# A change to a kernel

A Trainium2 kernel in raw Bass for eight cores. Each change is traced through the code before it is run; then its result is given, and at the end why.

## The inputs

From the reference program:

~~~python
D_MODEL = 1024
BATCH = 8
SEQ = 4096
DEPTH = 1
MIX_W = D_MODEL
FOX_W = MIX_W // 2
LRU_W = MIX_W - FOX_W
FOX_HEADS = 8
FOX_HD = FOX_W // FOX_HEADS
LRU_BLOCKS = 8
LRU_BW = LRU_W // LRU_BLOCKS
LRU_C = 8.0
CONV_K = 4
D_FF = 4 * D_MODEL
Q_BLOCK = 128
LN_EPS = 1e-5
DN_ALPHA = (2.0 * DEPTH) ** 0.25
DN_BETA = (8.0 * DEPTH) ** -0.25
Q_OFF = 0
K_OFF = Q_OFF + FOX_W
V_OFF = K_OFF + FOX_W
LX_OFF = V_OFF + FOX_W
LG_OFF = LX_OFF + LRU_W
FG_OFF = LG_OFF + LRU_W
IN_COLS = FG_OFF + FOX_HEADS
def setup_inputs(seed: int = 0) -> dict:
    key = jax.random.key(seed)
    ks = iter(jax.random.split(key, 32))
    f32 = jnp.float32
    def nrm(shape, scale):
        return jax.random.normal(next(ks), shape, f32) * scale
    d_in, d_ff = D_MODEL ** -0.5, D_FF ** -0.5
    x = jax.random.normal(next(ks), (BATCH, SEQ, D_MODEL), f32)
    w_in = nrm((DEPTH, D_MODEL, IN_COLS), d_in)
    w_in = w_in.at[:, :, V_OFF:V_OFF + FOX_W].multiply(DN_BETA)
    a0 = jax.random.uniform(next(ks), (DEPTH, LRU_W), f32, 0.9, 0.999)
    p = a0 ** (1.0 / LRU_C)
    lru_lambda = jnp.log(p) - jnp.log1p(-p)
    return {
        "x": x,
        "ffn1_w_gate": nrm((DEPTH, D_MODEL, D_FF), d_in),
        "ffn1_w_up": nrm((DEPTH, D_MODEL, D_FF), d_in),
        "ffn1_w_down": nrm((DEPTH, D_FF, D_MODEL), d_ff * DN_BETA),
        "ln1_g": 1.0 + nrm((DEPTH, D_MODEL), 0.02),
        "ln1_b": nrm((DEPTH, D_MODEL), 0.02),
        "w_in": w_in,
        "b_forget": 3.0 + nrm((DEPTH, FOX_HEADS), 0.1),
        "conv_w": nrm((DEPTH, CONV_K, LRU_W), CONV_K ** -0.5),
        "conv_b": nrm((DEPTH, LRU_W), 0.02),
        "rg_wa": nrm((DEPTH, LRU_BLOCKS, LRU_BW, LRU_BW), LRU_BW ** -0.5),
        "rg_ba": nrm((DEPTH, LRU_BLOCKS, LRU_BW), 0.02),
        "rg_wx": nrm((DEPTH, LRU_BLOCKS, LRU_BW, LRU_BW), LRU_BW ** -0.5),
        "rg_bx": nrm((DEPTH, LRU_BLOCKS, LRU_BW), 0.02),
        "lru_lambda": lru_lambda,
        "w_out": nrm((DEPTH, MIX_W, D_MODEL), (MIX_W ** -0.5) * DN_BETA),
        "ln2_g": 1.0 + nrm((DEPTH, D_MODEL), 0.02),
        "ln2_b": nrm((DEPTH, D_MODEL), 0.02),
        "ffn2_w_gate": nrm((DEPTH, D_MODEL, D_FF), d_in),
        "ffn2_w_up": nrm((DEPTH, D_MODEL, D_FF), d_in),
        "ffn2_w_down": nrm((DEPTH, D_FF, D_MODEL), d_ff * DN_BETA),
        "ln3_g": 1.0 + nrm((DEPTH, D_MODEL), 0.02),
        "ln3_b": nrm((DEPTH, D_MODEL), 0.02),
    }
~~~

## The kernel

This version passes the check below. Parts that the changes do not touch are left out, as marked.

~~~python
import collections
import math
import numpy as np
from contextlib import ExitStack
import concourse.bass as bass
import concourse.mybir as mybir
from concourse.bass_utils import run_bass_kernel_spmd
F32 = mybir.dt.float32
BF16 = mybir.dt.bfloat16
AF = mybir.ActivationFunctionType
ALU = mybir.AluOpType
D = 1024
S = 4096
DFF = 4096
T = 512
NT = S // T
NCH = S // 128
IN_COLS = 2568
ALPHA = 2.0 ** 0.25
LN_EPS = 1e-5
EPS_P = LN_EPS / (ALPHA * ALPHA)
C_FFN = 0.25 / ALPHA
C_MIX = 1.0 / ALPHA
NSLOT = 6
# ... lines 25 to 31 stand in the diff
    def din(name, shape):
        return nc.dram_tensor(name, list(shape), F32, kind="ExternalInput").ap()
    x_d = din("x", [S, D])
    xT_d = din("xT", [D, S])
    lng_d = [din("ln1_g", [1, D]), din("ln2_g", [1, D]), din("ln3_g", [1, D])]
    lnb_d = [din("ln1_b", [1, D]), din("ln2_b", [1, D]), din("ln3_b", [1, D])]
    wtl_d = din("w_tiles", [110, 128, 2048])
    wfg_d = din("w_fg", [128, 64])
    bf_d = din("b_forget", [1, 8])
    smallp_d = din("smallp", [128, 32])
    wa_d = din("rg_wa", [1, 8, 64, 64])
    wx_d = din("rg_wx", [1, 8, 64, 64])
    out_d = nc.dram_tensor("out", [S, D], F32, kind="ExternalOutput").ap()
    scr = nc.dram_tensor("wscr", [110, 128, 2048], BF16, kind="Internal").ap()
    def sb(name, shape, dt=F32):
        return stack.enter_context(nc.sbuf_tensor(name, list(shape), dt))
    def sem(name):
        return stack.enter_context(nc.semaphore(name))
    kT = sb("kT", [128, 4, S], BF16)
    Vf = sb("Vf", [128, VW], BF16)
    ws = sb("ws", [128, NSLOT, 2048], BF16)
    xres = sb("xres", [128, 2, 4, D])
    xT = sb("xTs", [128, 2, 8, T], BF16)
    hT = sb("hT", [128, 16, T], BF16)
    hT1 = Vf[:, 0:8192].rearrange("p (b n) -> p b n", b=16)
    qT = sb("qT", [128, 4, T], BF16)
    gel = sb("gel", [128, 4, T])
    lxu = sb("lxu", [128, 4 * (T + 3)])
    lx = lxu[:].rearrange("p (c n) -> p c n", c=4)
    lxu16 = lxu[:].bitcast(BF16)
    Pt = lxu16[:, 0:2048].rearrange("p (w e n) -> p w e n", w=2, e=2)
    foxT = lxu16[:, 2048:4096].rearrange("p (c n) -> p c n", c=4)
    wtmp = lxu[:, 0:1024].rearrange("p (w c n) -> p w c n", w=2, c=4)
    lruT = sb("lruT", [128, 4, T], BF16)
    lnp = sb("lnp", [128, 2, D])
    sg = sb("sg", [128, 2, T])
    xb = sg[:].rearrange("p a n -> p (a n)").bitcast(BF16).rearrange("p (w n) -> p w n", w=2)
    Ov = sb("Ov", [128, T])
    rs = sb("rs", [128, T])
    lru_u = Ov
    lru_r = rs
    lru_s = sb("lru_s", [128, T])
    lru_u16 = lru_s[:].bitcast(BF16)[:, 0:T]
    lru_g = sb("lru_g", [128, T])
# ... lines 76 to 81 stand in the diff
    wfg32 = sb("wfg32", [128, 8, 8])
    wfg = sb("wfg", [128, 8, 8], BF16)
    cumT = sb("cumT", [128, NCH, 8])
    biasT = sb("biasT", [128, NCH, 8])
    refbc = sb("refbc", [128, 8])
    smallp = sb("smallp_sb", [128, 32])
    lamc = sb("lamc", [128, 16])
    bfb = sb("bfb", [128, 8])
    fgz = sb("fgz", [128, 4, 8])
    fge = sb("fge", [128, 4, 8])
    fgs = sb("fgs", [128, 4, 8])
    state = sb("state", [128, 4])
    halo = sb("halo", [128, 4, 3])
    stat6 = sb("stat6", [128, 2, 4, 12])
    mv = sb("mv", [128, 2, 4, 2])
    rstd = sb("rstd", [128, 4])
    expo = sb("expo", [128, 1])
    pbig = stack.enter_context(nc.psum_tensor("pbig", [128, 8, 512], F32))
    def bank(b):
        return pbig[:, b, :]
# ... lines 102 to 112 stand in the diff
    s_c0 = sem("s_c0")
    s_const = sem("s_const")
    s_par = sem("s_par")
    s_zero = sem("s_zero")
    s_wcast = sem("s_wcast")
    s_lam = sem("s_lam")
    s_lamc = sem("s_lamc")
    s_stg = [sem("s_stg%d" % k) for k in range(NSTG)]
    s_cast = [sem("s_cast_dve"), sem("s_cast_act"), sem("s_cast_pool")]
    s_scr = [sem("s_scr%d" % k) for k in range(NSLOT)]
    s_ws = [sem("s_ws%d" % k) for k in range(NSLOT)]
    s_x0 = [[sem("s_x0_%d%d" % (p, h)) for h in range(2)] for p in range(2)]
    s_x = [sem("s_x%d" % p) for p in range(2)]
    s_ost = [sem("s_ost%d" % p) for p in range(2)]
    s_lnp = sem("s_lnp")
    s_g = sem("s_g")
    s_u = sem("s_u")
    s_dn = sem("s_dn")
    s_wdone = sem("s_wdone")
    s_wod = sem("s_wod")
# ... lines 133 to 139 left out
    s_y = sem("s_y")
    s_yo = sem("s_yo")
    s_stat = sem("s_stat")
    s_mv = sem("s_mv")
    s_ve2 = sem("s_ve2")
    s_rstd = sem("s_rstd")
    s_t1 = sem("s_t1")
    s_ln = sem("s_ln")
    s_xb = sem("s_xb")
    s_xt = sem("s_xt")
    s_ve = sem("s_ve")
    s_wd = sem("s_wd")
    s_fga = sem("s_fga")
    s_fge = sem("s_fge")
    s_fgl = sem("s_fgl")
    s_cum = sem("s_cum")
    s_bias = sem("s_bias")
    s_s = sem("s_s")
    s_p = sem("s_p")
    s_msk = sem("s_msk")
# ... lines 160 to 165 stand in the diff
    s_hs = sem("s_hs")
    s_cv = sem("s_cv")
    s_u16 = sem("s_u16")
    s_ga = sem("s_ga")
    s_ge = sem("s_ge")
    s_ae = sem("s_ae")
    s_gu = sem("s_gu")
    s_mx = sem("s_mx")
    s_sq = sem("s_sq")
    s_bt = sem("s_bt")
    s_sc = sem("s_sc")
    s_sta = sem("s_sta")
    s_lru = sem("s_lru")
    NPAR = 19 * 16
    def ford(k, i):
        if k == 0:
            return 0 if i == 0 else 2 * i - 1
        return 15 if i == 7 else 2 * i + 2
    def pj_wide(i, w):
        return 22 * i + (6 + w if w < 8 else 7 + w)
# ... lines 186 to 236 left out
    for i in range(NT - 1):
# ... lines 238 to 307 left out
    WG = [w_groups(pt) for pt in range(NT)]
    def wbank(pt, kind, idx):
        return (4 + WG[pt].index((kind, idx))) % 8
    def wait_evac(eng, pt, kind, idx):
        if kind == "t1":
            eng.wait_ge(s_xt, tp(1, pt, idx) + 1)
        elif kind == "t2":
            eng.wait_ge(s_xt, tp(2, pt - 1, idx) + 1)
        elif kind == "v":
            eng.wait_ge(s_ve, 4 * pt + idx + 1)
        elif kind == "fg":
            eng.wait_ge(s_fga, pt + 1)
        elif kind == "cum":
            eng.wait_ge(s_cum, 2 * pt + 2)
        else:
            eng.wait_ge(s_wd, 16 * pt + idx + 1)
    def wait_wfree(eng, pt, b):
        g = WG[pt]
        p = max(q for q in range(len(g)) if (4 + q) % 8 == b)
        wait_evac(eng, pt, *g[p])
    NJ = [4 * i + 4 for i in range(NT)]
    NU = [4 * n for n in NJ]
    U0 = [sum(NU[:i]) for i in range(NT)]
    A_START = [64 if i in (0, 7) else 2 for i in range(NT)]
# ... lines 332 to 337 stand in the diff
        u = (c + 1) * NJ[i]
        return UT[i][u] if u < NU[i] else FLUSH[i]
    def lru_t0(ph, i, c):
        return 16 * c if ph == "A" else (56, 72, 152, 168)[c]
    def lru_tile(ph, i):
        if ph == "A":
            return i if i in (0, 7) else None
        return i + 1 if i <= 5 else None
    def ln3_tile(ph, i):
        if ph == "A" and 1 <= i <= 6:
            return i - 1, 1
        if ph == "F" and i == 7:
            return 6, 40
        return None, 0
    def chunk_at(mh, r):
        return (mh + r // 4 if r < 64 else mh + 16 + (r - 64) // 4) if r % 4 == 0 else None
    def cast_ahead(eng, e_no, n, op):
        for m in range(0, LA + 1) if n == 0 else range(n + LA, n + LA + 1):
            if m >= NSEQ or new_of[m] < 0 or new_of[m] % 3 != e_no:
                continue
# ... lines 358 to 364 left out
    def tensor_program(pe):
# ... lines 366 to 368 left out
                pe.wait_ge(s_cast[o % 3], o // 3 + 1)
            else:
                pe.wait_ge(s_ws[m % NSLOT], 16 * ld_cnt[m])
            return m % NSLOT
        def qk(i, u):
            c, j = divmod(u, NJ[i])
            w = U0[i] + u
            if u == 0:
                pe.wait_ge(s_wd, 16 * i + 16)
                pe.wait_ge(s_ge, 8 * i + 8)
            else:
                pe.wait_ge(s_p, 2 * w)
            c0 = max(j - 4 * i, 0) * 128
            for e in range(2):
                p = slice(64 * e, 64 * e + 64)
                pe.matmul(bank(4 + e)[:, c0:T], lhsT=kT[p, c, j * 128:(j + 1) * 128], rhs=qT[p, c, c0:T],
                          start=True, stop=True).then_inc(s_s, 1)
        def pv(i, u):
            c, j = divmod(u, NJ[i])
            w = U0[i] + u
# ... lines 389 to 408 stand in the diff
            if c == 0:
                if i == 0:
                    pe.wait_ge(s_wcast, 3)
                wait_wfree(pe, i, 4)
                wait_wfree(pe, i, 5)
            else:
                pe.wait_ge(s_ge, 2 * g)
            pe.wait_ge(s_u16, g + 1)
            pe.matmul(bank(4), lhsT=wabd[:, c, :], rhs=lru_u16, start=True, stop=True).then_inc(s_ga, 1)
            pe.matmul(bank(5), lhsT=wxbd[:, c, :], rhs=lru_u16, start=True, stop=True).then_inc(s_ga, 1)
        def side(ph, i, t):
            li = lru_tile(ph, i)
            if li is not None:
                for c in range(4):
                    if t == lru_t0(ph, i, c) + 7:
                        lru_gates(li, c)
            if ph == "A":
                for u in units_at(i, t):
                    qk(i, u)
                    if u > 0:
# ... lines 429 to 431 left out
        def ffn(k, i, ph, pi):
# ... lines 433 to 446 left out
            for half in halves(k, i):
                mh = BASE["f", k, i, half]
                for r in range(96):
                    if ph is not None:
                        side(ph, pi, t)
                    if r < 64:
# ... lines 453 to 462 left out
                        for d4 in range(4):
# ... lines 464 to 469 left out
                            ins = pe.matmul(bank(b), lhsT=ws[:, sl, dc * 256 + (fc % 2) * 128:dc * 256 + (fc % 2 + 1) * 128],
                                            rhs=xT[:, par, dc, :], start=dc == 0, stop=dc == 7)
                        if q == 1:
                            ins.then_inc(s_g, 1)
                        elif q == 3:
                            ins.then_inc(s_u, 1)
                    else:
# ... lines 477 to 485 left out
                        for fcl in range(4):
                            fc = 4 * q + fcl
                            ins = pe.matmul(bank(tc), lhsT=hT[:, fc, tc * 128:(tc + 1) * 128],
                                            rhs=ws[:, sl, fcl * 512:(fcl + 1) * 512], start=fc == 0, stop=fc == 15)
                        if q == 3:
                            ins.then_inc(s_dn, 1)
                        elif tc == 3:
                            ins.then_inc(s_wdone, 1)
                    t += 1
        def ffn_both():
            for s_ix in range(32):
# ... lines 497 to 500 left out
                for up in range(2):
                    sl = weight(2 * (fc // 2) + up)
                    for dc in range(8):
                        if s_ix in (0, 2) and up == 0 and dc % 4 == 0:
                            pe.wait_ge(s_x0[tile][dc // 4], 16)
                        ins = pe.matmul(bank(bg + up), lhsT=ws[:, sl, dc * 256 + (fc % 2) * 128:dc * 256 + (fc % 2 + 1) * 128],
                                        rhs=xT[:, tile, dc, :], start=dc == 0, stop=dc == 7)
                    ins.then_inc(s_u if up else s_g, 1)
            for dh in range(2):
                for q in range(4):
                    sl = weight(16 + 4 * dh + q)
                    for tile in range(2):
                        for tc in range(4):
# ... lines 514 to 518 left out
                            for fcl in range(4):
                                fc = 4 * q + fcl
                                ins = pe.matmul(bank(b), lhsT=(hT1 if tile else hT)[:, fc, tc * 128:(tc + 1) * 128],
                                                rhs=ws[:, sl, fcl * 512:(fcl + 1) * 512], start=fc == 0, stop=fc == 15)
                            if q == 3:
                                ins.then_inc(s_dn, 1)
                            elif tile == 1 and tc == 3:
                                ins.then_inc(s_wdone, 1)
        def transposes(st, i, tc, b):
            o = tp(st, i, tc)
            pe.wait_ge(s_const, 1)
            pe.wait_ge(s_xb, o + 1)
            for dc in range(8):
                ins = pe.transpose(out=bank16(b)[:, dc * 128:(dc + 1) * 128], in_=xb[:, o % 2, dc * 128:(dc + 1) * 128],
                                   identity=identb[:])
            ins.then_inc(s_tp, 1)
        def out_proj(i):
            m = BASE["out", i]
            for dh in range(2):
                for cb in range(2):
                    sl = weight(m + 2 * dh + cb)
                    for tc in range(4):
                        b = 4 * (1 - dh) + tc
                        if cb == 0:
                            if dh == 0 and tc == 0:
# ... lines 544 to 551 stand in the diff
                        else:
                            pe.wait_ge(s_fox, 4 * i + 4)
                        for ml in range(4):
                            mc = 4 * (1 - cb) + ml
                            ins = pe.matmul(bank(b), lhsT=mixT(mc)[:, tc * 128:(tc + 1) * 128],
                                            rhs=ws[:, sl, ml * 512:(ml + 1) * 512], start=cb == 0 and ml == 0,
                                            stop=cb == 1 and ml == 3)
                        if cb == 1:
                            ins.then_inc(s_wo, 1)
                    if cb == 0:
                        ins.then_inc(s_wod, 1)
                    if cb == 0 and dh == 1 and i < 7:
                        for tc in range(2):
                            pe.wait_ge(s_yo, 8 * i + tc + 1)
                            transposes(1, i + 1, tc, 4 + tc)
        def projection(pt):
            m = BASE["in", pt]
            par = pt % 2
            for p, (kind, idx) in enumerate(WG[pt]):
                b = (4 + p) % 8
                if pt > 0 and p < 2:
# ... lines 573 to 581 left out
                if kind == "t1":
                    transposes(1, pt, idx, b)
                elif kind == "t2":
                    transposes(2, pt - 1, idx, b)
                elif kind == "v":
                    pe.wait_ge(s_xt, tp(1, pt, idx) + 1)
                    for dc in range(8):
                        sl = weight(m + dc // 4)
                        ins = pe.matmul(bank(b), lhsT=xT[:, par, dc, idx * 128:(idx + 1) * 128],
                                        rhs=ws[:, sl, (dc % 4) * 512:(dc % 4 + 1) * 512], start=dc == 0, stop=dc == 7)
                        if idx == 3 and dc == 3:
                            ins.then_inc(s_v0, 1)
                    ins.then_inc(s_pj, 1)
                elif kind == "fg":
                    if pt == 0:
                        pe.wait_ge(s_wcast, 1)
                    for tc in range(4):
                        for dc in range(8):
                            ins = pe.matmul(bank(b)[:, tc * 8:(tc + 1) * 8], lhsT=xT[:, par, dc, tc * 128:(tc + 1) * 128],
                                            rhs=wfg[:, dc, :], start=dc == 0, stop=dc == 7)
                    ins.then_inc(s_pj, 1)
                elif kind == "cum":
                    pe.wait_ge(s_fgl, pt + 1)
                    cums = bank(b)[:, 0:32].rearrange("p (t h) -> p t h", t=4)
                    cref = bank(b)[:, 32:40]
                    pe.matmul(cums, lhsT=tri[:], rhs=fgs[:], start=True, stop=False)
                    for t1 in range(3):
                        pe.matmul(cums[:, t1 + 1:4, :], lhsT=ones[:],
                                  rhs=fgs[:, t1, :].unsqueeze(1).to_broadcast([128, 3 - t1, 8]), start=False, stop=pt == 0 and t1 == 2)
                    if pt > 0:
                        pe.wait_ge(s_cum, 2 * pt)
                        pe.matmul(cums, lhsT=e127[:], rhs=cumT[:, 4 * pt - 1, :].unsqueeze(1).to_broadcast([128, 4, 8]),
                                  start=False, stop=True)
                    pe.matmul(cref, lhsT=ones[:], rhs=fgs[:, 0, :], start=True, stop=False)
                    ins = pe.matmul(cref, lhsT=ones[:], rhs=fgs[:, 1, :], start=False, stop=pt == 0)
                    if pt > 0:
                        ins = pe.matmul(cref, lhsT=e127[:], rhs=cumT[:, 4 * pt - 1, :], start=False, stop=True)
                    ins.then_inc(s_pj, 1)
                else:
                    sl = weight(m + 2 + idx // 2)
                    for dc in range(8):
                        ins = pe.matmul(bank(b), lhsT=ws[:, sl, dc * 256 + (idx % 2) * 128:dc * 256 + (idx % 2 + 1) * 128],
                                        rhs=xT[:, par, dc, :], start=dc == 0, stop=dc == 7)
                    ins.then_inc(s_pj, 1)
# ... lines 626 to 628 left out
        for i in range(NT):
# ... lines 630 to 637 left out
                out_proj(7)
                for tc in range(4):
                    pe.wait_ge(s_yo, 8 * 7 + tc + 1)
                    transposes(2, 7, tc, 4 + tc)
                ffn(1, 7, "F", 7)
    def scalar_program(act):
        def cast(n):
            cast_ahead(act, 1, n, act.copy)
        def exps(i, u):
            c, j = divmod(u, NJ[i])
            w = U0[i] + u
            if u == 0:
                act.wait_ge(s_bias, i + 1)
                act.wait_ge(s_lru, 4 * i + 4)
                act.wait_ge(s_hs, 4 * i + 4)
            c0 = max(j - 4 * i, 0) * 128
            for e in range(2):
                act.wait_ge(s_s, 2 * w + e + 1)
                act.activation(out=Pt[:, w % 2, e, c0:T], in_=bank(4 + e)[:, c0:T], func=AF.Exp, scale=0.125,
                               bias=biasT[:, j, 2 * c + e:2 * c + e + 1]).then_inc(s_p, 1)
# ... lines 658 to 664 stand in the diff
                act.wait_ge(s_lamc, 3)
            act.wait_ge(s_ga, 2 * g + 1)
            act.wait_ge(s_sc, g)
            act.activation(out=lru_r[:], in_=bank(4), func=AF.Tanh, scale=0.5, bias=lamc[:, 8 + c:9 + c]).then_inc(s_ge, 1)
            act.wait_ge(s_ga, 2 * g + 2)
            act.wait_ge(s_lru, g)
            act.activation(out=lru_g[:], in_=bank(5), func=AF.Tanh, scale=0.5, bias=lamc[:, 12 + c:13 + c]).then_inc(s_ge, 1)
            act.wait_ge(s_ge, 2 * g + 1)
            act.activation(out=lru_s[:], in_=lru_r[:], func=AF.Exp, scale=lamc[:, 4 + c:5 + c],
                           bias=lamc[:, 4 + c:5 + c]).then_inc(s_ae, 1)
            act.wait_ge(s_ae, 2 * g + 1)
            act.activation(out=lru_r[:], in_=lru_r[:], func=AF.Exp, scale=lamc[:, c:c + 1],
                           bias=lamc[:, c:c + 1]).then_inc(s_ae, 1)
        def lru_root(i, c):
            g = 4 * i + c
            act.wait_ge(s_mx, g + 1)
            act.activation(out=lru_s[:], in_=lru_s[:], func=AF.Sqrt, bias=1.0, scale=1.0).then_inc(s_sq, 1)
        def side(ph, i, t):
            li = lru_tile(ph, i)
            if li is not None:
# ... lines 685 to 689 left out
            if ph == "A":
                for u in units_at(i, t):
                    exps(i, u)
                for c in range(4):
                    if t == pair_end(i, c):
                        out_copy(i, c)
        def ffn(k, i, ph, pi):
            f = ford(k, i)
            t = 0
            for half in halves(k, i):
                for r in range(96):
# ... lines 701 to 705 left out
                    if r < 64 and r % 4 == 1:
                        fc = r // 4
                        act.wait_ge(s_g, EB[f, half] + fc + 1)
                        act.activation(out=sg[:, fc % 2, :], in_=bank(2 * (fc % 2)), func=AF.Tanh, scale=0.5).then_inc(s_th, 1)
                    t += 1
        def ffn_both():
            for s_ix in range(32):
                if s_ix % 2 == 0:
                    cast(s_ix // 2)
                act.wait_ge(s_g, s_ix + 1)
                if s_ix >= 2:
                    act.wait_ge(s_h, s_ix - 1)
                act.activation(out=sg[:, s_ix % 2, :], in_=bank(2 * (s_ix % 4)), func=AF.Tanh, scale=0.5).then_inc(s_th, 1)
            for n in range(16, 24):
                cast(n)
        def evac_t(st, i, tc, b):
            act.wait_ge(s_tp, tp(st, i, tc) + 1)
            act.copy(out=xT[:, i % 2, :, tc * 128:(tc + 1) * 128],
                     in_=bank16(b).rearrange("p (d n) -> p d n", d=8)).then_inc(s_xt, 1)
        def projection(pt):
            m = BASE["in", pt]
            for p, (kind, idx) in enumerate(WG[pt]):
                b = (4 + p) % 8
                if kind == "t1":
                    if idx < 2:
                        cast(m + idx)
                    evac_t(1, pt, idx, b)
                elif kind == "t2":
# ... lines 734 to 740 stand in the diff
                elif kind == "wide":
                    if idx % 2 == 0:
                        cast(m + 2 + idx // 2)
                    if idx == 4:
                        act.wait_ge(s_fge, pt + 1)
                        act.activation(out=fgs[:], in_=fge[:], func=AF.Ln, bias=1.0).then_inc(s_fgl, 1)
                    act.wait_ge(s_pj, pj_wide(pt, idx))
                    c = idx % 4
                    if idx < 4:
                        act.copy(out=lx[:, c, 3:3 + T], in_=bank(b)).then_inc(s_wd, 1)
                    elif idx < 8:
                        act.activation(out=gel[:, c, :], in_=bank(b), func=AF.Gelu_apprx_tanh).then_inc(s_wd, 1)
                    elif idx < 12:
                        act.copy(out=qT[:, c, :], in_=bank(b)).then_inc(s_wd, 1)
                    else:
                        act.copy(out=kT[:, c, pt * T:(pt + 1) * T], in_=bank(b)).then_inc(s_wd, 1)
        ffn_both()
        ffn(0, 0, None, 0)
        act.wait_ge(s_par, NPAR)
        act.activation(out=lamc[:, 0:4], in_=smallp[:, 28:32], func=AF.Exp, scale=-1.0).then_inc(s_lam, 1)
# ... lines 761 to 763 left out
        for i in range(NT):
# ... lines 765 to 776 left out
    def vector_program(dve):
# ... lines 778 to 780 left out
            for tc in range(4):
                dve.wait_ge(s_stat, 8 * ST[st, i] + 4 + tc + 1)
                dve.bn_aggr(out=mv[:, i % 2, tc, :], in_=stat6[:, i % 2, tc, :]).then_inc(s_mv, 1)
        def norm_a(st, i, tc):
            q = 4 * LN[st, i] + tc
            xs = xres[:, i % 2, tc, :]
            dve.wait_ge(s_lnp, 32 * (LN[st, i] + 1))
            dve.wait_ge(s_mv, q + 1)
            dve.scalar_tensor_tensor(out=xs, in0=xs, scalar=mv[:, i % 2, tc, 0:1], in1=lnp[:, 0, :],
                                     op0=ALU.subtract, op1=ALU.mult).then_inc(s_t1, 1)
        def norm_b(st, i, tc):
            q = 4 * LN[st, i] + tc
            xs = xres[:, i % 2, tc, :]
            dve.wait_ge(s_t1, q + 1)
            dve.wait_ge(s_rstd, LN[st, i] + 1)
            dve.scalar_tensor_tensor(out=xs, in0=xs, scalar=rstd[:, tc:tc + 1], in1=lnp[:, 1, :],
                                     op0=ALU.mult, op1=ALU.add).then_inc(s_ln, 1)
        def norm(st, i, tc):
            norm_a(st, i, tc)
            norm_b(st, i, tc)
        def row_sums(i, c):
# ... lines 802 to 814 stand in the diff
            if k == 0:
                dve.wait_ge(s_hal, g + 1)
                dve.wait_ge(s_wd, 16 * i + c + 1)
                dve.wait_ge(s_fox, 4 * i)
                dve.wait_ge(s_gu, g)
                dve.tensor_scalar(out=lru_u[:], in0=lx[:, c, 0:T], scalar1=smallp[:, c * 4:c * 4 + 1],
                                  scalar2=smallp[:, 16 + c:17 + c], op0=ALU.mult, op1=ALU.add).then_inc(s_cv, 1)
            else:
                dve.wait_ge(s_cv, 4 * g + k)
                dve.scalar_tensor_tensor(out=lru_u[:], in0=lx[:, c, k:k + T], scalar=smallp[:, c * 4 + k:c * 4 + k + 1],
                                         in1=lru_u[:], op0=ALU.mult, op1=ALU.add).then_inc(s_cv, 1)
        def conv_cast(i, c):
            g = 4 * i + c
            dve.wait_ge(s_cv, 4 * g + 4)
            dve.wait_ge(s_sc, g)
            dve.tensor_copy(out=lru_u16, in_=lru_u[:]).then_inc(s_u16, 1)
        def lru_in(i, c):
            g = 4 * i + c
            dve.wait_ge(s_ge, 2 * g + 2)
            dve.scalar_tensor_tensor(out=lru_g[:], in0=lru_g[:], scalar=1.0, in1=lru_u[:],
                                     op0=ALU.add, op1=ALU.mult).then_inc(s_gu, 1)
            dve.wait_ge(s_ae, 2 * g + 1)
            dve.tensor_scalar(out=lru_s[:], in0=lru_s[:], scalar1=-1.0, scalar2=-1.0, op0=ALU.mult, op1=ALU.max).then_inc(s_mx, 1)
        def lru_scan(i, c):
# ... lines 839 to 848 left out
            dve.tensor_copy(out=state[:, c:c + 1], in_=lru_g[:, T - 1:T]).then_inc(s_sta, 1)
# ... lines 850 to 852 left out
        def side(ph, i, t):
# ... lines 854 to 856 left out
                    aggregate(3, ni)
                for tc in range(4):
                    if t == t0 + 1 + 6 * tc:
                        norm_a(3, ni, tc)
                    if t == t0 + 4 + 6 * tc:
                        norm_b(3, ni, tc)
            li = lru_tile(ph, i)
            if li is not None:
                for c in range(4):
                    o = t - lru_t0(ph, i, c)
                    if 0 <= o < 4:
                        conv(li, c, o)
                    elif o == 4:
                        conv_cast(li, c)
                    elif o == 8:
                        lru_in(li, c)
                    elif o == 13:
                        lru_scan(li, c)
            if ph == "A":
                for c in range(4):
# ... lines 877 to 885 stand in the diff
            par = i % 2
            t = 0
            for half in halves(k, i):
                for r in range(96):
                    n = chunk_at(BASE["f", k, i, half], r)
                    if n is not None:
                        cast(n)
                    if ph is not None:
                        side(ph, pi, t)
                    if r < 64:
                        fc, q = divmod(r, 4)
                        e = EB[f, half] + fc
                        if q == 2:
                            dve.wait_ge(s_th, e + 1)
                            dve.scalar_tensor_tensor(out=sg[:, fc % 2, :], in0=sg[:, fc % 2, :], scalar=1.0, in1=bank(2 * (fc % 2)),
                                                     op0=ALU.add, op1=ALU.mult).then_inc(s_w, 1)
                        elif q == 3:
                            dve.wait_ge(s_w, e + 1)
                            dve.wait_ge(s_u, e + 1)
                            dve.tensor_tensor(out=hT[:, fc, :], in0=sg[:, fc % 2, :], in1=bank(2 * (fc % 2) + 1),
                                              op=ALU.mult).then_inc(s_h, 1)
                    else:
                        dh, dd = divmod(r - 64, 16)
                        q, tc = divmod(dd, 4)
                        if q == 3:
# ... lines 911 to 915 left out
                            dve.scalar_tensor_tensor(out=xs, in0=bank(tc), scalar=C_FFN, in1=xs, op0=ALU.mult, op1=ALU.add).then_inc(s_y, 1)
# ... lines 917 to 920 left out
        def ffn_both():
            for s_ix in range(32):
# ... lines 923 to 927 left out
                dve.scalar_tensor_tensor(out=sg[:, s_ix % 2, :], in0=sg[:, s_ix % 2, :], scalar=1.0, in1=bank(bg),
# ... lines 929 to 931 left out
                dve.tensor_tensor(out=(hT1 if tile else hT)[:, fc, :], in0=sg[:, s_ix % 2, :], in1=bank(bg + 1),
                                  op=ALU.mult).then_inc(s_h, 1)
            for dh in range(2):
                for q in range(4):
                    cast(16 + 4 * dh + q)
                for tile in range(2):
                    if dh == 0:
                        dve.wait_ge(s_x[tile], 16)
                    for tc in range(4):
                        xs = xres[:, tile, tc, dh * 512:(dh + 1) * 512]
                        dve.wait_ge(s_dn, 8 * dh + 4 * tile + tc + 1)
                        dve.scalar_tensor_tensor(out=xs, in0=bank(4 * tile + tc), scalar=C_FFN, in1=xs,
                                                 op0=ALU.mult, op1=ALU.add).then_inc(s_y, 1)
        def out_add(i, dh):
            for tc in range(4):
# ... lines 947 to 949 left out
                dve.scalar_tensor_tensor(out=xs, in0=bank(4 * (1 - dh) + tc), scalar=C_MIX, in1=xs,
# ... lines 951 to 953 left out
        def forget(pt):
            dve.wait_ge(s_pj, 22 * pt + 5)
            dve.tensor_tensor(out=fgz[:], in0=bank(wbank(pt, "fg", 0))[:, 0:32].rearrange("p (t h) -> p t h", t=4),
                              in1=bfb[:].unsqueeze(1).to_broadcast([128, 4, 8]), op=ALU.add).then_inc(s_fga, 1)
        def cumulate(pt):
# ... lines 959 to 961 left out
            dve.tensor_copy(out=cumT[:, 4 * pt:4 * pt + 4, :],
                            in_=bank(b)[:, 0:32].rearrange("p (t h) -> p t h", t=4)).then_inc(s_cum, 1)
            dve.tensor_copy(out=refbc[:], in_=bank(b)[:, 32:40]).then_inc(s_cum, 1)
            dve.wait_ge(s_cum, 2 * pt + 2)
            dve.tensor_tensor(out=biasT[:, 0:nj, :], in0=cumT[:, 0:nj, :], in1=refbc[:].unsqueeze(1).to_broadcast([128, nj, 8]),
# ... lines 967 to 992 left out
        for i in range(NT):
# ... lines 994 to 1031 left out
    def gpsimd_program(pool):
        def cast(n):
            cast_ahead(pool, 2, n, pool.tensor_copy)
        def inv_std(st, i):
            l = LN[st, i]
            pool.wait_ge(s_mv, 4 * l + 4)
            if l > 0:
                pool.wait_ge(s_ln, 4 * l)
            pool.tensor_scalar(out=rstd[:], in0=mv[:, i % 2, :, 1], scalar1=EPS_P, scalar2=1.0,
                               op0=ALU.add, op1=ALU.mult).then_inc(s_ve2, 1)
            pool.wait_ge(s_ve2, l + 1)
            pool.tensor_tensor(out=rstd[:], in0=rstd[:], in1=expo[:, 0:1].to_broadcast([128, 4]), op=ALU.pow).then_inc(s_rstd, 1)
        def to_bf16(st, i):
            for tc in range(4):
                o = tp(st, i, tc)
                pool.wait_ge(s_ln, 4 * LN[st, i] + tc + 1)
                if o >= 2:
                    pool.wait_ge(s_tp, o - 1)
                pool.tensor_copy(out=xb[:, o % 2, :], in_=xres[:, i % 2, tc, :]).then_inc(s_xb, 1)
        def mask(i, u):
            c, j = divmod(u, NJ[i])
            w = U0[i] + u
            if j >= 4 * i:
                c0 = (j - 4 * i) * 128
                blk = Pt[:, w % 2, :, c0:c0 + 128]
# ... lines 1057 to 1062 stand in the diff
            if i > 0:
                pool.wait_ge(s_hs, g - 3)
            else:
                pool.wait_ge(s_zero, 2)
            pool.tensor_copy(out=lx[:, c, 0:3], in_=halo[:, c, :]).then_inc(s_hal, 1)
            pool.wait_ge(s_hal, g + 1)
            pool.tensor_copy(out=halo[:, c, :], in_=lx[:, c, T:T + 3]).then_inc(s_hs, 1)
        def lru_drive(i, c):
            g = 4 * i + c
            pool.wait_ge(s_sq, g + 1)
            pool.wait_ge(s_gu, g + 1)
            pool.tensor_tensor(out=lru_s[:], in0=lru_s[:], in1=lru_g[:], op=ALU.mult).then_inc(s_bt, 1)
        def load_xt(i):
            for hf in range(2):
                pool.dma_start(out=xT[:, i % 2, 4 * hf:4 * hf + 4, :],
                               in_=xT_d[512 * hf:512 * hf + 512, i * T:(i + 1) * T].rearrange("(d p) t -> p d t", p=128)
                               ).then_inc(s_x0[i % 2][hf], 16)
        def side(ph, i, t):
            ni, t0 = ln3_tile(ph, i)
            if ni is not None and t == t0:
                inv_std(3, ni)
            li = lru_tile(ph, i)
            if li is not None:
                for c in range(4):
                    o = t - lru_t0(ph, i, c)
                    if o == 0:
                        halo_in(li, c)
                    elif o == 10:
                        lru_drive(li, c)
# ... lines 1092 to 1097 stand in the diff
        def ffn(k, i, ph, pi):
            t = 0
            for half in halves(k, i):
                for r in range(96):
                    n = chunk_at(BASE["f", k, i, half], r)
                    if n is not None:
                        cast(n)
                    if ph is not None:
                        side(ph, pi, t)
                    t += 1
        def ffn_both():
            for n in range(24):
                cast(n)
        load_xt(0)
        pool.memset(identb[:], 1.0)
# ... lines 1113 to 1119 stand in the diff
        pool.affine_select(out=identb[:], in_=identb[:], pattern=[[1, 128]], compare_op=ALU.is_equal, fill=0.0, base=0, channel_multiplier=-1)
        pool.affine_select(out=tri[:], in_=tri[:], pattern=[[1, 128]], compare_op=ALU.is_ge, fill=0.0, base=0, channel_multiplier=-1)
        pool.affine_select(out=e127[:], in_=e127[:], pattern=[[0, 128]], compare_op=ALU.is_equal, fill=0.0, base=-127,
                           channel_multiplier=1).then_inc(s_const, 1)
        pool.wait_ge(s_x0[0][1], 16)
        load_xt(1)
        ffn_both()
        ffn(0, 0, None, 0)
        inv_std(1, 0)
        cast(BASE["in", 0])
        cast(BASE["in", 0] + 1)
# ... lines 1131 to 1136 stand in the diff
                for e in range(4):
                    cast(BASE["out", i] + e)
                m = BASE["in", i + 1]
                inv_std(1, i + 1)
                to_bf16(1, i + 1)
                cast(m)
                cast(m + 1)
                inv_std(2, i)
                for e in range(2):
                    cast(m + 2 + e)
# ... lines 1147 to 1152 stand in the diff
                ffn(1, 6, "A", 7)
                inv_std(2, 7)
                to_bf16(2, 7)
                ffn(1, 7, "F", 7)
                inv_std(3, 7)
    def sync_program(sp):
        def store(m):
            if 0 <= m < NSEQ and kept[m]:
                o = new_of[m]
                sp.wait_ge(s_cast[o % 3], o // 3 + 1)
                sp.dma_start(out=scr[seq[m][0]], in_=ws[:, m % NSLOT, :]).then_inc(s_scr[m % NSLOT], 16)
        def pump(m):
            o = new_of[m]
            if o >= 0:
                if o >= NSTG:
                    sp.wait_ge(s_cast[o % 3], o // 3)
                if m == 2:
                    sp.wait_ge(s_x0[0][1], 16)
                sp.dma_start(out=stg_ap(o % NSTG), in_=wtl_d[seq[m][0]].rearrange("p (a n) -> p a n", a=4)).then_inc(s_stg[o % NSTG], 16)
            else:
# ... lines 1173 to 1189 left out
        def load_x(i):
            if i >= 2:
                sp.wait_ge(s_ost[i % 2], 64 * (i // 2))
            sp.dma_start(out=xres[:, i % 2, :, :],
                         in_=x_d[i * T:(i + 1) * T, :].rearrange("(c p) d -> p c d", p=128)).then_inc(s_x[i % 2], 16)
        def store_out(i):
            for tc in range(4):
                sp.wait_ge(s_ln, 4 * LN[3, i] + tc + 1)
                sp.dma_start(out=out_d[i * T + tc * 128:i * T + (tc + 1) * 128, :],
# ... lines 1199 to 1231 left out
        def params():
            sp.wait_ge(s_c0, 1)
            for c in range(4):
                for hf in range(2):
                    p = slice(hf * 64, (hf + 1) * 64)
# ... lines 1237 to 1252 left out
        for i in range(NT):
# ... lines 1254 to 1269 left out
        for p in range(2):
            sp.wait_ge(s_ost[p], 64 * (NT // 2))
# ... lines 1272 to 1280 left out
def _pack_small(conv_w, conv_b, rg_ba, rg_bx, lru_lambda):
# ... lines 1282 to 1286 left out
    sp[:, 16:20] = np.asarray(conv_b, np.float32)[0].reshape(4, 128).T
    sp[:, 20:24] = np.asarray(rg_ba, np.float32)[0].reshape(4, 128).T
    sp[:, 24:28] = np.asarray(rg_bx, np.float32)[0].reshape(4, 128).T
    sp[:, 28:32] = np.asarray(lru_lambda, np.float32)[0].reshape(4, 128).T
    return sp
def _tile_weights(wg, wu, wd, win, wout):
    def cols(w, c0):
        return w[:, c0:c0 + 256].reshape(8, 128, 256).transpose(1, 0, 2).reshape(128, 2048)
    def rows(w, r0, c0):
        return w[r0:r0 + 512, c0:c0 + 512].reshape(4, 128, 512).transpose(1, 0, 2).reshape(128, 2048)
    tiles = []
    for k in range(2):
# ... lines 1299 to 1305 left out
        if k == 0:
            for a in range(2):
                tiles.append(rows(win, a * 512, 1024))
            for c0 in (1536, 1792, 2048, 2304, 0, 256, 512, 768):
                tiles.append(cols(win, c0))
# ... lines 1311 to 1315 left out
def kernel(x, ffn1_w_gate, ffn1_w_up, ffn1_w_down, ln1_g, ln1_b, w_in, b_forget,
# ... lines 1317 to 1332 left out
    for b in range(8):
        m = dict(shared)
        m["x"] = xs[b]
        m["xT"] = np.ascontiguousarray(xs[b].T)
# ... lines 1337 to 1339 left out
~~~

## The check

Each version is built for the chip and then run in the instruction-level simulator with its race detector on. The run must end, and the outputs must be finite and agree with the reference within bounds. A version can fail by a data race, a semaphore race, a deadlock, NaN or inf, wrong values, a read of memory that it has not written, or a refusal by the build. The simulator fills memory that was never written with NaN and refuses most reads of bytes that still belong to an earlier tile.

## Change 1, to the kernel above

~~~diff
--- before.py
+++ after.py
@@ -25,7 +25,8 @@
 NSTG = 3
 LA = 3
 NTICK = 192
-VW = NCH * 512 + 64
+VB = 528
+VW = NCH * VB
 def build_program():
     nc = bass.Bass("TRN2", target_bir_lowering=False)
     stack = ExitStack()
@@ -76,6 +77,7 @@
     identb = sb("identb", [128, 128], BF16)
     tri = sb("tri", [128, 128])
     ones = sb("ones", [128, 128])
+    sums = sb("sums", [128, T])
     e127 = sb("e127", [128, 128])
     wabd = sb("wabd", [128, 4, 128], BF16)
     wxbd = sb("wxbd", [128, 4, 128], BF16)
@@ -102,11 +104,13 @@
     def bank16(b):
         return pbig[:, b, :].bitcast(BF16)
     def vblk(j):
-        return Vf[:, j * 512:(j + 1) * 512]
+        return Vf[:, j * VB:(j + 1) * VB].rearrange("p (h n) -> p h n", h=8)[:, :, 0:64]
+    def vwin(j, c, e):
+        return Vf[:, j * VB + 132 * c + 2 * e:j * VB + 132 * c + 2 * e + 128]
     def stg_ap(s_):
         if s_ == 0:
             return kT[:, :, 3072:4096].bitcast(F32)
-        return Vf[:, (8 + 8 * s_) * 512:(16 + 8 * s_) * 512].bitcast(F32).rearrange("p (a n) -> p a n", a=4)
+        return Vf[:, VW - 4096 * (3 - s_):VW - 4096 * (2 - s_)].bitcast(F32).rearrange("p (a n) -> p a n", a=4)
     def mixT(mc):
         return foxT[:, mc, :] if mc < 4 else lruT[:, mc - 4, :]
     CAT = {("f", 0): 0, "in": 48, "out": 58, ("f", 1): 62}
@@ -160,6 +164,8 @@
     s_pv = sem("s_pv")
     s_ova = sem("s_ova")
     s_ovd = sem("s_ovd")
+    s_one = sem("s_one")
+    s_rs = sem("s_rs")
     s_ri = sem("s_ri")
     s_fox = sem("s_fox")
     s_hal = sem("s_hal")
@@ -332,6 +338,7 @@
     A_END = [90 if i == 0 else 184 for i in range(NT)]
     UT = [[A_START[i] + u * (A_END[i] - A_START[i]) // NU[i] for u in range(NU[i])] for i in range(NT)]
     FLUSH = [UT[i][-1] + 1 for i in range(NT)]
+    RECIP = [5 if UT[i][NJ[i]] - UT[i][0] > 8 else 1 for i in range(NT)]
     def units_at(i, t):
         return [u for u in range(NU[i]) if UT[i][u] == t]
     def pair_end(i, c):
@@ -389,20 +396,17 @@
             if u == 0:
                 wait_wfree(pe, i, 6)
                 wait_wfree(pe, i, 7)
-                pe.wait_ge(s_const, 1)
+                pe.wait_ge(s_one, i + 1)
             elif j == 0:
-                pe.wait_ge(s_ova, 4 * i + c)
-                pe.wait_ge(s_ovd, 4 * i + c)
+                pe.wait_ge(s_ova, 2 * (4 * i + c))
+                pe.wait_ge(s_ovd, 2 * (4 * i + c))
             pe.wait_ge(s_p, 2 * w + 2)
             if j >= 4 * i:
                 pe.wait_ge(s_msk, 16 * i + 4 * c + (j - 4 * i) + 1)
             c0 = max(j - 4 * i, 0) * 128
             for e in range(2):
-                pe.matmul(bank(6)[64 * e:64 * e + 64, c0:T], lhsT=vblk(j)[:, (2 * c + e) * 64:(2 * c + e + 1) * 64],
-                          rhs=Pt[:, w % 2, e, c0:T], start=j == 0, stop=j == NJ[i] - 1)
-            for e in range(2):
-                ins = pe.matmul(bank(7)[64 * e:64 * e + 64, c0:T], lhsT=Vf[:, VW - 64:VW],
-                                rhs=Pt[:, w % 2, e, c0:T], start=j == 0, stop=j == NJ[i] - 1)
+                ins = pe.matmul(bank(6 + e)[:, c0:T], lhsT=vwin(j, c, e), rhs=Pt[:, w % 2, e, c0:T],
+                                start=j == 0, stop=j == NJ[i] - 1)
             ins.then_inc(s_pv, 1)
         def lru_gates(i, c):
             g = 4 * i + c
@@ -544,8 +548,8 @@
                                 pe.wait_ge(s_lru, 4 * i + 4)
                                 pe.wait_ge(s_p, 2 * (U0[i] + NU[i]))
                             elif dh == 0 and tc == 2:
-                                pe.wait_ge(s_ova, 4 * i + 4)
-                                pe.wait_ge(s_ovd, 4 * i + 4)
+                                pe.wait_ge(s_ova, 2 * (4 * i + 4))
+                                pe.wait_ge(s_ovd, 2 * (4 * i + 4))
                             elif dh == 1:
                                 f = ford(0, i + 1) if i < 7 else ford(1, 6)
                                 pe.wait_ge(s_y, YB[f, 1] + 4 + tc + 1)
@@ -658,7 +662,9 @@
         def out_copy(i, c):
             act.wait_ge(s_pv, U0[i] + (c + 1) * NJ[i])
             act.wait_ge(s_fox, 4 * i + c)
-            act.copy(out=Ov[:], in_=bank(6)).then_inc(s_ova, 1)
+            for e in range(2):
+                p = slice(64 * e, 64 * e + 64)
+                act.copy(out=Ov[p, :], in_=bank(6 + e)[p, :]).then_inc(s_ova, 1)
         def lru_acts(i, c):
             g = 4 * i + c
             if g == 0:
@@ -734,7 +740,7 @@
                     evac_t(2, pt - 1, idx, b)
                 elif kind == "v":
                     act.wait_ge(s_pj, 22 * pt + idx + 1)
-                    act.copy(out=vblk(4 * pt + idx), in_=bank(b)).then_inc(s_ve, 1)
+                    act.copy(out=vblk(4 * pt + idx), in_=bank(b).rearrange("p (h n) -> p h n", h=8)).then_inc(s_ve, 1)
                 elif kind == "fg":
                     act.wait_ge(s_fga, pt + 1)
                     act.activation(out=fge[:], in_=fgz[:], func=AF.Exp, scale=-1.0).then_inc(s_fge, 1)
@@ -802,13 +808,14 @@
             dve.wait_ge(s_pv, U0[i] + (c + 1) * NJ[i])
             dve.wait_ge(s_fox, 4 * i + c)
             dve.wait_ge(s_sc, 4 * i + 4)
-            dve.tensor_copy(out=rs[:], in_=bank(7)).then_inc(s_ovd, 1)
+            dve.tensor_copy(out=sums[64:96, :], in_=bank(6)[64:96, :]).then_inc(s_ovd, 1)
+            dve.tensor_copy(out=sums[32:64, :], in_=bank(7)[32:64, :]).then_inc(s_ovd, 1)
         def inverse(i, c, hf):
-            dve.wait_ge(s_ovd, 4 * i + c + 1)
+            dve.wait_ge(s_rs, 32 * (4 * i + c + 1))
             dve.reciprocal(out=rs[:, hf * 256:(hf + 1) * 256], in_=rs[:, hf * 256:(hf + 1) * 256]).then_inc(s_ri, 1)
         def finish(i, c):
             dve.wait_ge(s_ri, 2 * (4 * i + c) + 2)
-            dve.wait_ge(s_ova, 4 * i + c + 1)
+            dve.wait_ge(s_ova, 2 * (4 * i + c + 1))
             dve.tensor_tensor(out=foxT[:, c, :], in0=Ov[:], in1=rs[:], op=ALU.mult).then_inc(s_fox, 1)
         def conv(i, c, k):
             g = 4 * i + c
@@ -877,9 +884,9 @@
                     o = t - pair_end(i, c)
                     if o == 0:
                         row_sums(i, c)
-                    elif o == 1 or o == 2:
-                        inverse(i, c, o - 1)
-                    elif o == 3:
+                    elif o == RECIP[i] or o == RECIP[i] + 1:
+                        inverse(i, c, o - RECIP[i])
+                    elif o == RECIP[i] + 2:
                         finish(i, c)
         def ffn(k, i, ph, pi):
             f = ford(k, i)
@@ -1057,6 +1064,15 @@
                 pool.wait_ge(s_p, 2 * w + 2)
                 pool.affine_select(out=blk, in_=blk, pattern=[[0, 2], [1, 128]], compare_op=ALU.is_ge, fill=0.0,
                                    base=0, channel_multiplier=-1).then_inc(s_msk, 1)
+        def spread_sums(i, c):
+            g = 4 * i + c
+            pool.wait_ge(s_ovd, 2 * g + 2)
+            pool.wait_ge(s_fox, g)
+            pool.dma_start(out=rs[0:64, :], in_=sums[64:65, :].unsqueeze(1).to_broadcast([1, 64, T])).then_inc(s_rs, 16)
+            pool.dma_start(out=rs[64:128, :], in_=sums[63:64, :].unsqueeze(1).to_broadcast([1, 64, T])).then_inc(s_rs, 16)
+        def v_ones(i):
+            pool.wait_ge(s_ve, 4 * i + 4)
+            pool.memset(Vf[:, 4 * i * VB:(4 * i + 4) * VB].rearrange("p (c n) -> p c n", c=16)[:, :, 64:66], 1.0).then_inc(s_one, 1)
         def halo_in(i, c):
             g = 4 * i + c
             pool.wait_ge(s_wd, 16 * i + c + 1)
@@ -1092,6 +1108,9 @@
             if ph == "A":
                 for u in units_at(i, t):
                     mask(i, u)
+                for c in range(4):
+                    if t == pair_end(i, c):
+                        spread_sums(i, c)
             if ph == "F" and i <= 5 and t == 162:
                 pool.wait_ge(s_u, 32 * (ford(1, i) + 1))
                 load_xt(i + 2)
@@ -1113,7 +1132,6 @@
         pool.memset(tri[:], 1.0)
         pool.memset(ones[:], 1.0)
         pool.memset(e127[:], 1.0)
-        pool.memset(Vf[:, VW - 64:VW], 1.0)
         pool.memset(expo[:, 0:1], -0.5)
         pool.memset(wtmp, 0.0).then_inc(s_c0, 1)
         pool.wait_ge(s_c0, 1)
@@ -1131,6 +1149,7 @@
         to_bf16(1, 0)
         for e in range(8):
             cast(BASE["in", 0] + 2 + e)
+        v_ones(0)
         for i in range(NT):
             if i < 7:
                 ffn(0, i + 1, "A", i)
@@ -1147,6 +1166,7 @@
                 to_bf16(2, i)
                 for e in range(6):
                     cast(m + 4 + e)
+                v_ones(i + 1)
                 if i < 6:
                     ffn(1, i, "F", i)
             else:
~~~

### Trace

1. Hunks in order.
- Constants: `VB = 528`, `VW = 32*528 = 16896` (was 16448).
- New SBUF tensor `sums` [128,512] fp32.
- `vblk` becomes 8 groups of 66 columns with 64 used; `vwin` is a 128-column window; `stg_ap(1)` and `stg_ap(2)` move in `Vf`.
- New semaphores `s_one`, `s_rs`.
- `RECIP` tick offsets.
- `pv`: two matmuls, one each into banks 6 and 7; waits on `s_one`, and doubled `s_ova`/`s_ovd`.
- `out_proj`: doubled counts.
- `out_copy`: two half copies into `Ov`. V evacuation: 3-D copy.
- `row_sums`: two copies into `sums`; `inverse` waits `s_rs`; `finish` waits doubled `s_ova`.
- DVE `side`: `RECIP` schedule.
- Pool: `spread_sums` (two DMAs into `rs`), `v_ones`, their calls, and the old ones memset removed.

2. Window columns. In a pair's 132 columns, the even head is 0..63, gap 64..65, odd head 66..129, gap 130..131. `v_ones` views 2112 columns as `c=16`, n=132 and writes 64:66. With e=0 the window is 0..127: rows 0..63 of bank 6 are the even head, rows 64 and 65 are sums. With e=1 it is 2..129: gap columns 64,65 land on rows 62,63, and the odd head on rows 64..127 of bank 7. `sums[64:65]` takes bank 6 row 64 and `sums[63:64]` takes bank 7 row 63, both sums. Are columns 130,131, never filled with ones, read? The last is 129, so no. Last window end: 31*528+396+2+128 = 16894, inside 16896.

3. Accumulation. At j=0, c0=0 for every tile, so `start` covers the full bank width. Each head now has a bank of its own, so the clearing of a 2 KiB bank by a first matmul, as the Trainium skill's PSUM page describes it, cannot touch the other head. Later diagonal blocks write narrower columns without `start`, which accumulates.

4. Staging and `hT1`. `stg_ap(1)` = 8704:12800 and `stg_ap(2)` = 12800:16896, while `hT1` = 0:8192: disjoint. Tile 3's V ends at 16*528 = 8448, below 8704. Tile 4 is the first to meet staging. Staged tiles are early uses of the 110 weight tiles, and the last of them are in FFN 2 of tile 2, before tile 4's projection. PE waits `s_cast` for those weights, and the chain PE, `s_pj`, ACT, `s_ve`, Pool orders `v_ones(4)` after them. `v_ones(0)` overwrites columns of `hT1`; it waits `s_ve >= 4`, which follows `s_pj` from PE, after PE's `ffn_both` reads in its in-order stream. Closed.

5. Who writes ones before the first read? `pe.wait_ge(s_one, i + 1)` at u=0; tile 0 needs 1 from `v_ones(0)`, tile 3 needs 4, tile 7 needs 8 from the call in i=6. That call stands outside `if i < 6`, so eight increments exist. `v_ones` waits for 4i+4 evacuations, so V is covered too.

6. Could `v_ones` stall Pool in a cycle? Before `v_ones(0)` Pool has done `to_bf16(1, 0)` and all ten input casts; V comes first in `s_pj` order (22i+idx+1). For i+1, `to_bf16(2, i)` and the casts up to m+9 precede it. Nothing that V evacuation needs from Pool comes later. Closed.

7. `sums` and `rs` hazards. For g, `row_sums` waits `s_fox >= g`, reached after `finish(g-1)`, which is after `s_rs >= 32g`; so the earlier DMAs have finished reading `sums`. Pool waits `s_ovd >= 2g+2` before both DMAs (g=0: 2, g=31: 64). Is `rs` still live as `lru_r`? DVE waits `s_sc >= 4i+4` ahead of the copies, and Pool inherits that through `s_ovd`. The next recurrence writes `lru_r` only after conv's `s_fox >= 4*i`, through `s_u16` and `s_ga`.

8. `s_rs` counting. The Trainium skill's DMA page warns about two DMAs sharing a semaphore. Here the two of a pair are waited on together, at 32(g+1), and the next pair's are issued only after `s_fox >= g+1`. No partial count can satisfy the wait.

9. Ticks and deadlock. DVE's `row_sums(c)` waits for `finish(c-1)` on the same queue, so the finish tick must come first. Tile 0: UT = 64+26u//16, pair ends at 70, 77, 83, 89. The gap test gives 6, so RECIP=1, finishes at 73, 80, 86, 92; only second-half FFN remains for tile 1, and 92 < 96. Tile 1: pair spacing about 45, flush 179, finish 186. Tile 6: UT[111]=182, flush 183, finish 190. Tile 7: pair spacing 30, RECIP=5, UT[127]=64+119=183, flush 184, finish 191, the last of 192 ticks. It fits exactly. The exact tick counts rest on `halves`, which is left out; `NTICK = 192` and the 90/184 ends agree.

10. Within tick 70 of tile 0: PE issues qk(4), then pv(3); ACT runs exps(4) then the out copies; Pool runs mask(4), which waits on exps(4), then `spread_sums`, which waits on DVE's copies and those on pv(3). DVE's `inverse` at 71 waits on that DMA. pv(3)'s own mask came at the previous unit. In tile 7, where two units can share a tick, PE order is qk(u), pv(u-1), qk(u+1), pv(u), so exps(u+1) precedes the out copy that pv(u) needs. No cycle.

11. PSUM conflict. ACT reads bank 6 partitions 0..63 while DVE may read bank 6 partitions 64..95; in bank 7 ACT has 64..127 and DVE 32..63. These are disjoint quadrants, which the Trainium skill's PSUM page measured clean. Reuse of the banks by pv waits `2*(4*i+c)` on both semaphores; `out_proj` at tc=2 waits 8i+8 on both, before banks 6 and 7.

12. Operand legality. Copy starts 0, 32, 64 are quadrant starts. The Pool memset is in SBUF. The DMA reads one partition with a zero step of 64, then 512 elements; a source may repeat. Its shape is [1,64,512] against destination [64,512]: element counts agree at 32768. Whether the builder insists on equal ranks is not shown.

13. Space, in bytes: kT 32768, Vf 33792, ws 24576, xres 32768, xTs 16384, hT 16384, qT 4096, gel 8192, lxu 8240, lruT 4096, lnp 8192, sg 4096 give 193584. Ov, rs, lru_s, lru_g, sums add 10240: 203824. identb, tri, ones, e127, wabd, wxbd add 3840: 207664. The remaining small tensors add 3604: 211268. Usable is about 208 KiB (about 212,800), leaving about 1,500 for padding. It fits if the approximate limit holds.

14. Weighing. No fault is established. The riskiest new access is the DMA into `rs`, closed by `dve.wait_ge(s_rs, 32 * (4 * i + c + 1))` on the reader side and Pool's `s_ovd`/`s_fox` waits on the writer side. Residual risks are a builder refusal over DMA ranks or space, and a bank check coarser than a quadrant. The forecast is a pass.

Verdict before the run: it passes the check (chance of passing: 77 in 100).

### Result

The version passed the check. It also gave the right result on a Trainium2 chip.

## Why change 1 passed

A near version deadlocked:

~~~text
DeadlockException: Deadlock detected!
simulate(): machine quiescent with 5 timeline(s) still parked — deadlock:
  Core 0: DVE waits for an instruction of its own.
  Core 0: DVE is stuck at I-27507 (EventSemaphore, just before kernel.py:810): s_fox (Sem172) is 1 and must be >= 2. DVE I-27513 (TensorTensor, kernel.py:818) would add 1, but comes 6 instructions after this wait, on the same engine; 29 more instructions would add to it.
  Core 0: PE is stuck at I-2250 (EventSemaphore, just after kernel.py:390): s_ova (Sem167) is 4 and must be >= 6. ACT I-22671 (TensorCopy, kernel.py:666) would add 1, but comes 1 instruction after I-22670, where ACT is stuck; 59 more instructions would add to it.
[cut]
~~~

From that version to this one:

~~~diff
--- before.py
+++ after.py
@@ -339,4 +339,5 @@
     UT = [[A_START[i] + u * (A_END[i] - A_START[i]) // NU[i] for u in range(NU[i])] for i in range(NT)]
     FLUSH = [UT[i][-1] + 1 for i in range(NT)]
+    RECIP = [5 if UT[i][NJ[i]] - UT[i][0] > 8 else 1 for i in range(NT)]
     def units_at(i, t):
         return [u for u in range(NU[i]) if UT[i][u] == t]
@@ -884,7 +885,7 @@
                     if o == 0:
                         row_sums(i, c)
-                    elif o == 5 or o == 6:
-                        inverse(i, c, o - 5)
-                    elif o == 7:
+                    elif o == RECIP[i] or o == RECIP[i] + 1:
+                        inverse(i, c, o - RECIP[i])
+                    elif o == RECIP[i] + 2:
                         finish(i, c)
         def ffn(k, i, ph, pi):
~~~

The easiest place to break is tile 0's tick schedule on the vector queue. `row_sums(i, c)` holds `dve.wait_ge(s_fox, 4 * i + c)`, and only `finish(i, c - 1)` on that same queue supplies the last count. The code therefore needs each finish placed ahead of the next pair's sums.

For tile 0 the pair ends are 70, 77, 83 and 89. The near version used fixed offsets 5, 6 and 7:

- `finish(0)` fell at tick 77. It still ran, because the `c` loop reaches it before `row_sums(0, 1)`.
- `finish(1)` fell at 84, after `row_sums(0, 2)` at 83.

The message shows this: DVE is stuck with `s_fox` at 1 needing 2, and I-27513, which would add 1, comes 6 instructions later on the same engine. PE then waits for `s_ova` to reach 6 from 4. That is pair 3's first `pv`; likely `out_copy(0, 2)` is held by the same `s_fox`.

`RECIP` gives tile 0 offset 1, since its gap of 6 is not above 8. Its finishes move to 73, 80, 86 and 92, each before the next pair's sums. Wider tiles keep offset 5, and tile 7 ends at tick 191. The version then passed the check and, separately, gave the right result on the chip.

The trace in hindsight. Step 9 decided it: it names the same-queue dependence and recounts the ticks of tiles 0, 1, 6 and 7 correctly. One phrase in it is too strong: "the finish tick must come first". An equal tick also works, as `finish(0)` at 77 beside `row_sums(0, 1)` in the near version shows, with `s_fox` reaching 1.

Step 9's phase lengths rested on the left-out `halves`, and step 10's PE order on the left-out call after `if u > 0:`. The pass agrees with both.

It also settles that the builder accepts the DMA of step 12 and that step 13's total of 211268 bytes fits. The detector accepted the quadrant split of step 11, and the chip gave the right result with it.

To carry over. When a step on an in-order queue is delayed by fixed ticks and the next round's first instruction there waits for its count, compare the delay with the smallest gap between rounds, here tile 0's 6 ticks, and place equal ticks by the order of the code.
